# A change to a kernel

A Trainium2 kernel in raw Bass. Each change is traced through the code before it is run; then its result is given, and at the end why.

## The inputs

From the reference program:

~~~python
D_MODEL = 1024
BATCH = 1
SEQ = 256
DEPTH = 2
HEAD_DIM = 64
N_HEADS = D_MODEL // HEAD_DIM
SB_HEADS = N_HEADS // 2
NSA_HEADS = N_HEADS - SB_HEADS
NSA_KV_GROUPS = 2
FOX_HEADS = N_HEADS
CMP_LEN = 32
CMP_STRIDE = 16
SEL_LEN = 64
SEL_TOP = 16
WINDOW = 512
N_BRANCH = 3
Q_BLOCK = 128
ROPE_THETA = 500000.0
ROT_DIM = HEAD_DIM // 4
D_FF = 256 * ((8 * D_MODEL // 3 + 255) // 256)
CONV_WIDTH = 3
NORM_EPS = 1e-6
N_EVEN = (DEPTH + 1) // 2
N_ODD = DEPTH // 2
SB_W = SB_HEADS * HEAD_DIM
NSA_QW = NSA_HEADS * HEAD_DIM
NSA_KVW = NSA_KV_GROUPS * HEAD_DIM
EVEN_SPLITS = (SB_W, SB_W, SB_W, NSA_QW) + (NSA_KVW,) * 6 + (NSA_HEADS * N_BRANCH,)
EVEN_IN = sum(EVEN_SPLITS)
FOX_W = FOX_HEADS * HEAD_DIM
ODD_SPLITS = (FOX_W, FOX_W, FOX_W, FOX_HEADS)
ODD_IN = sum(ODD_SPLITS)
N_A_LAYERS = DEPTH // 2
N_B_LAYERS = DEPTH - N_A_LAYERS
D_FF_2 = 2816
A_HEADS = 8
A_KEY_DIM = 128
A_VAL_DIM = D_MODEL // A_HEADS
A_FORGET_DIM = A_HEADS * A_KEY_DIM
A_CHUNK = 64
B_GROUPS = 3
def setup_inputs(seed=0):
    out = dict(first_inputs(seed))
    for name, value in second_inputs(seed + 1).items():
        if name != "x":
            out[name + "_2"] = value
    return out
def setup_inputs(seed=0):
    import zlib
    import numpy as np
    out = dict(_drawn_inputs(seed))
    spreads = {}
    factors = {'ev_cmp_pos_k': 8.0, 'ffn_conv_b': 3.286, 'k_gain_2': 4.075, 'b_q_gain_2': 3.897}
    for name, (base, spread) in spreads.items():
        noise = np.random.default_rng([zlib.crc32(name.encode()), seed]).standard_normal(out[name].shape)
        drawn = base * np.exp(spread * noise) if base else spread * noise
        out[name] = jnp.asarray(drawn.astype(out[name].dtype))
    for name, factor in factors.items():
        out[name] = (out[name] * factor).astype(out[name].dtype)
    return out
~~~

## The kernel

This version passes the check below. Parts that the changes do not touch are left out, as marked.

~~~python
import math
from contextlib import ExitStack
import numpy as np
import concourse.bass as bass
from concourse import mybir
P = 128
T = 256
D = 1024
KT = D // P
DFF = 2816
CW = 256
NJ = DFF // CW
# ... lines 13 to 16 left out
N_CMP = 15
# ... lines 18 to 26 left out
PLAN = ("even", "conv0", "fox", "conv1", "glu0", "hgrn", "glu1", "kv", "glu2", "dilated", "glu3")
GAIN_ROW = {"even": 0, "fox": 8, "conv0": 16, "conv1": 24, "final": 32, "kv": 40, "glu0": 48, "hgrn": 56,
            "glu1": 64, "glu2": 72, "dilated": 80, "glu3": 88}
# ... lines 30 to 99 left out
def build(nc, A, out, plan=PLAN):
    ctx = ExitStack()
    with ctx:
# ... lines 103 to 105 left out
        def sem(name):
            return ctx.enter_context(nc.semaphore(name))
# ... lines 108 to 126 left out
        bank = [ctx.enter_context(nc.psum_tensor(f"bank{i}", [P, 512], F32)) for i in range(8)]
# ... lines 128 to 162 left out
        chunk_mul = sem("chunk_mul")
# ... lines 164 to 195 left out
        streams = {
# ... lines 197 to 204 left out
            "dilated": [cols("dq", CW * (4 * g + hg)) for hg in range(4) for g in range(3)]
# ... lines 206 to 209 left out
        def prep(block, y, after=None):
            nonlocal n_x, n_st, n_xg, n_sq
            r = {"y": y, "x0": n_x, "xg0": n_xg, "sq0": n_sq, "st": n_st, "kind": y if isinstance(y, str) else "add",
                 "after": after}
# ... lines 214 to 243 left out
        lo_by = []
        for b in plan:
            if b in ffn_in:
                lo_by += ["V"] * (3 * NJ)
            elif b == "kv":
                lo_by += ["V" if c % 2 == 0 or c == 1 else "P" for c in range(len(streams[b]))]
            elif b == "dilated":
                lo_by += ["V" for c in range(len(streams[b]))]
            elif b in ("even", "hgrn"):
                lo_by += ["V"] * len(streams[b])
            else:
                lo_by += ["P" if c % 3 == 2 and c > 2 else "V" for c in range(len(streams[b]))]
        lo_count = [lo_by[:n + 1].count(e) for n, e in enumerate(lo_by)]
# ... lines 257 to 259 left out
        assert len(lo_by) == len(words) == total_chunks
# ... lines 261 to 263 left out
        def wait_split(eng, n, it=None):
            if it is None:
                eng.wait_ge(lo_ok[lo_by[n]], lo_count[n])
            else:
                e = lo_by[n + CHUNKS_TURN]
                eng.wait_ge(lo_ok[e], PER_TURN[e] * it + (lo_count[n + CHUNKS_TURN] - PER_TURN[e]))
# ... lines 270 to 274 left out
        def split_lo(eng, ns, n, it=0):
            eng.wait_ge(hi_ok, n + 1 + CHUNKS_TURN * it)
            w = words[n]
            ns.tensor_tensor(lo[n % RING][:, 0:w], ring[n % RING][:, 0:w], hi[n % RING][:, 0:w].bitcast(F32),
                             ALU.subtract).then_inc(lo_ok[lo_by[n]], 1)
# ... lines 280 to 288 left out
        def lo_half(dve, i):
# ... lines 290 to 295 left out
            nc.vector.tensor_tensor(lo[0][:, o], ring[0][:, o], hi[0][:, o].bitcast(F32),
                                    ALU.subtract).then_inc(half_lo if i == 0 else lo_ok[lo_by[0]], 1)
# ... lines 298 to 301 left out
        def lo_until(dve, n):
            while done_lo[0] <= min(n, total_chunks - 1):
                if lo_by[done_lo[0]] == "V":
                    split_lo(dve, nc.vector, done_lo[0])
                done_lo[0] += 1
        def alpha(b):
            return 0.5 if b.startswith("glu") else 1.0
        before = {plan[i + 1] if i + 1 < len(plan) else "end": plan[i] for i in range(len(plan))}
        def slot(n, width=CW, of=None):
            return (ring if of is None else of)[n % RING][:, 0:KT * width].rearrange("p (k n) -> p k n", k=KT)
        def product(out_, lh, ll, rh, rl, start, stop, **kw):
            nc.tensor.matmul(out_, lh, rh, start=start, stop=False, **kw)
            nc.tensor.matmul(out_, lh, rl, start=False, stop=False, **kw)
            return nc.tensor.matmul(out_, ll, rh, start=False, stop=stop, **kw)
        soft_sem = {k: sem("soft_" + k) for k in ("qk", "masked", "max", "exp", "rec", "p", "turned", "pt", "pv", "oh", "o")}
        soft_total = dict.fromkeys(soft_sem, 0)
        class Soft:
            def __init__(self, units, ns, late, att, pt, nm, rr, copies, held=(), woven=False):
                self.woven = woven
                self.units, self.ns, self.late, self.att, self.pt, self.nm, self.rr = units, ns, late, att, pt, nm, rr
                self.lag = 2 if late else 1
                self.copies, self.held = copies, held
# ... lines 324 to 330 stand in the diff
                self.low_first = set()
                n, pairs = len(units), 1 + max(un["pair"] for un in units)
                gates = sum(un.get("gate") is not None for un in units)
                adds = {"qk": n * ns, "masked": 2 * n * ns, "max": 2 * n, "exp": 2 * n,
                        "rec": n + gates, "p": 2 * n, "turned": 2 * n * ns, "pt": 2 * n * ns,
                        "pv": n * ns, "oh": pairs - len(held), "o": pairs}
                self.base = {k: soft_total[k] for k in adds}
                for k, m in adds.items():
                    soft_total[k] += m
            def at(self, k, n):
                return soft_sem[k], self.base[k] + n
            def hook(self, where, eng_name, i, eng):
                if i in where[eng_name]:
                    where[eng_name][i](eng)
        def soft_bank(w, e):
            return bank[(2 * w + e) % 3]
        def soft_out(pair):
            return bank[6 + pair % 2][:, 0:T]
        def soft_pe(pe, s):
            U, ns = len(s.units), s.ns
            def scores(i, g):
# ... lines 352 to 354 left out
                w = i * ns + g
# ... lines 356 to 367 left out
            def turn(j, g):
                w = j * ns + g
# ... lines 370 to 382 left out
            def pv(w):
                u, g = divmod(w, ns)
# ... lines 385 to 397 left out
                for e in range(2):
                    last = nc.tensor.matmul(out[e][:, P:T], un["subs"][e][g]["v"][1], s.pt[w % 2][e][:, T:384], start=False,
                                            stop=un["last"] and g == ns - 1, skip_group_check=True)
                last.then_inc(soft_sem["pv"], 1)
            for i in range(U + s.lag):
                s.hook(s.before, "pe", i, pe)
                for g in range(ns):
# ... lines 405 to 410 left out
                    if i >= s.lag and (i not in s.exps_first or s.woven):
                        turn(i - s.lag, g)
                if i >= s.lag and i in s.exps_first and not s.woven:
                    for g in range(ns):
                        turn(i - s.lag, g)
                s.hook(s.after, "pe", i, pe)
            pv(U * ns - 1)
        def scaled(s, u, e):
            a, rr = s.att[u % s.nr][e], s.rr[:, 2 * (u % 4) + e, :]
            return [(a[:, :, c0:c1], a[:, :, c0:c1], rr[:, r:r + 1].unsqueeze(2).broadcast_to([P, s.ns, c1 - c0]))
                    for c0, c1, r in ((0, T, 3), (T, 384, 2))]
        def soft_pool(pool, s):
            for u in range(len(s.units)):
                pool.wait_ge(*s.at("rec", u + 1))
                for e in range(2):
# ... lines 426 to 431 stand in the diff
            def masks(i):
                un = s.units[i]
                if i >= s.nr and not s.woven:
                    dve.wait_ge(*s.at("turned", 2 * ns * (i - s.nr + 1)))
                a = s.att[i % s.nr]
                for g in range(ns):
                    w = i * ns + g
                    if s.woven and i >= 1 and g == ns - 1:
                        weights(i - 1)
                    if un.get("wait") is not None:
                        dve.wait_ge(*un["wait"][g])
                    dve.wait_ge(*s.at("qk", w + 1))
                    if i >= s.nr and s.woven:
                        dve.wait_ge(*s.at("turned", 2 * (w - s.nr * ns) + 2))
                    for e in range(2):
# ... lines 447 to 450 left out
                for e in range(2):
                    dve.wait_ge(*s.at("masked", 2 * ns * (i + 1) - 1 + e))
# ... lines 453 to 472 left out
            def pair_low(u):
# ... lines 474 to 476 left out
                if pair < len(s.held):
                    dve.wait_ge(*s.at("pv", ns * (u + 1)))
# ... lines 479 to 482 left out
                nc.vector.tensor_tensor(l, src, h.bitcast(F32), ALU.subtract).then_inc(soft_sem["o"], 1)
            lows = 0
            for i in range(U + (1 if s.late else 0)):
                s.hook(s.before, "dve", i, dve)
# ... lines 487 to 495 left out
                s.hook(s.mid, "dve", i, dve)
# ... lines 497 to 500 left out
                s.hook(s.after, "dve", i, dve)
            for u in range(lows, U):
                s.hook(s.tail, "dve", u, dve)
                pair_low(u)
        def soft_act(act, s):
            U, ns = len(s.units), s.ns
            def pair_out(u):
                un = s.units[u]
                if un["last"] and un["pair"] >= len(s.held):
                    act.wait_ge(*s.at("pv", ns * (u + 1)))
# ... lines 511 to 519 left out
            def turned(j, parts=None):
                for g in range(ns) if parts is None else parts:
                    w = j * ns + g
# ... lines 523 to 527 left out
            for i in range(U + s.lag):
                s.hook(s.before, "act", i, act)
                u, j = (i - 1 if s.late else i), i - s.lag
                if s.woven:
                    for g in range(ns):
                        s.hook({"act": s.part}, "act", (i, g), act)
# ... lines 534 to 537 left out
                    s.hook({"act": s.before_exps}, "act", i, act)
                    if i < U:
                        exps(i)
                    s.hook(s.mid, "act", i, act)
                    s.hook(s.after, "act", i, act)
# ... lines 543 to 545 left out
                if s.late:
                    s.hook(s.mid, "act", i, act)
                if j >= 0:
                    turned(j)
                if not s.late:
                    s.hook(s.mid, "act", i, act)
# ... lines 552 to 555 left out
                s.hook(s.after, "act", i, act)
# ... lines 557 to 682 left out
        def pe_ffn(pe, b):
            F, n = info[b]["ff0"], info[b]["c0"]
            ff_in(pe, 0, 0, n, F, first_xg(b))
            if info[b]["prep"]["after"] == "kv":
# ... lines 687 to 709 left out
        def last_of_conv(dve, j, par, F, A, conv, ub, rs2):
# ... lines 711 to 726 left out
            def low(e):
                dve.wait_ge(gh_ok, A + j + 1 + e)
                nc.vector.tensor_tensor(gl[:, par, e, :], ff_g[:, par, e, :], gh[:, par, e, :].bitcast(F32),
                                        ALU.subtract).then_inc(ff_act, 1)
# ... lines 731 to 737 left out
        def dve_ff_step(dve, b, j, par, F, first, conv, it=None):
# ... lines 739 to 744 left out
            elif not first:
                lo_until(dve, m + 3)
# ... lines 747 to 752 left out
            if conv is not None and not first and it is None and j == NJ - 1:
                last_of_conv(dve, j, par, F, A, conv, ub, rs2)
                lo_until(dve, m + (5 if b == "conv0" else 4))
# ... lines 756 to 759 left out
            else:
                lo_until(dve, m + (3 if first or par == 0 else 4))
# ... lines 762 to 779 left out
            if first:
                lo_until(dve, m + 4)
# ... lines 782 to 786 left out
            nc.vector.tensor_tensor(gl[:, par, :, :], ff_g[:, par, :, :], gh[:, par, :, :].bitcast(F32),
                                    ALU.subtract).then_inc(ff_act, 1)
            if it is not None:
                split_lo(dve, nc.vector, m + 5, it)
            elif not first:
                lo_until(dve, m + (5 if par or b == "conv0" else 4))
# ... lines 793 to 830 left out
        def ff_loop(eng, step, b, done, rescale=None):
# ... lines 832 to 837 left out
            if b == FINAL and rescale is not None:
                rescale(eng)
            with eng.Fori(0, LOOPED) as i:
                for s in range(2):
                    step(2 * i + (1 + s), (1 + s) % 2, F, False, conv, i)
            done[0] += CHUNKS_TURN * LOOPED
# ... lines 844 to 849 left out
        def dve_prep(dve, b, scale):
            r = info[b]["prep"]
            def low(i):
                dve.wait_ge(xh_new, r["xg0"] + i + 1)
                for e in range(2):
                    t = 2 * i + e
                    last = nc.vector.scalar_tensor_tensor(xl[:, t, :], x[:, t, :], gain_of(b, t),
                                                          xh[:, t, :].bitcast(F32), ALU.mult, ALU.subtract)
                last.then_inc(xg_new, 1)
            for i in range(4):
# ... lines 860 to 865 left out
                if r["kind"] == "add" and r["y"][i][0] == "c" and i < 3:
                    lo_until(dve, r["y"][i][1] + 2)
# ... lines 868 to 879 left out
            if b != "end":
                lo_until(dve, info[b]["c0"] + (2 if r["kind"] == "regain" else 1))
# ... lines 882 to 890 left out
            if b == FINAL:
                lo_until(dve, info[b]["c0"] + 2)
# ... lines 893 to 901 left out
            lo_until(dve, info[b]["c0"] + 3)
# ... lines 903 to 914 left out
        def y_bank_of(b, i):
            return bank[{"even": (3, 5, 6, 7), "fox": (3, 0, 1, 2), "hgrn": (1, 0, 2, 4),
                         "dilated": (3, 0, 1, 2)}.get(info[b]["prep"]["after"], (4, 5, 6, 7))[i]]
# ... lines 918 to 924 left out
        def outputs_in_xh(r):
            return r["kind"] == "add" and r["y"][0][0] == "c" and r["after"] not in ("even", "fox", "hgrn", "dilated")
# ... lines 927 to 932 left out
        def act_prep(act, b):
# ... lines 934 to 959 left out
            for i in range(4):
                nc.scalar.activation(sq[:, 2 * i:2 * i + 2, :], x[:, 2 * i:2 * i + 2, :], ACT.Square).then_inc(sq_new, 1)
            if b == FINAL:
                hi_until(act, info[b]["c0"] + 2)
                for t in range(KT):
                    nc.scalar.activation(fin_x2[:, t, :], x[:, t, :], ACT.Square,
# ... lines 966 to 975 left out
        def make_even():
# ... lines 977 to 986 left out
            RT = take(2, T)
# ... lines 988 to 994 left out
            CS, CP = take(16, 16), take(16, 16)
# ... lines 996 to 1080 left out
            def sb_low(dve, grp):
                for i in range(2):
                    p = 2 * grp + i
                    dve.wait_ge(sb_o, p + 1)
                    nc.vector.tensor_tensor(out_l[:, p, :], sb_bank(grp, 2 * i)[:, 0:T], out_h[:, p, :].bitcast(F32),
                                            ALU.subtract).then_inc(sb_ol, 1)
# ... lines 1087 to 1126 left out
            def dve_rope(dve, r):
# ... lines 1128 to 1130 left out
                nc.vector.scalar_tensor_tensor(RT[:, :, :], halves(bank[rot_bank[r]]), rope_scale[r], two(SINR[:, :]),
# ... lines 1132 to 1134 left out
                nc.vector.tensor_tensor(rope_dst[r], rope_dst[r], RT[:, :, :], ALU.add).then_inc(rope, 1)
# ... lines 1136 to 1187 left out
            cs, cp = CS[:, :, 0:N_CMP], CP[:, :, 0:N_CMP]
            def dve_cmp_scores(dve):
# ... lines 1190 to 1195 left out
                nc.vector.tensor_reduce(CM[:, :], cs, AXX, ALU.max).then_inc(c_v, 1)
                dve.wait_ge(c_v, 2)
                nc.vector.tensor_tensor(cs, cs, CM[:, :].unsqueeze(2).broadcast_to([P, 16, N_CMP]),
                                        ALU.subtract).then_inc(c_v, 1)
            def dve_cmp_weights(dve):
# ... lines 1201 to 1203 left out
                nc.vector.tensor_reduce(CD[:, :], cs, AXX, ALU.add).then_inc(c_v, 1)
# ... lines 1205 to 1215 left out
                nc.vector.tensor_tensor(cp, cs, CM[:, :].unsqueeze(2).broadcast_to([P, 16, N_CMP]),
                                        ALU.mult).then_inc(c_p, 1)
            def act_cmp_exps(act):
                act.wait_ge(c_v, 3)
                nc.scalar.activation(cs, cs, ACT.Exp).then_inc(c_e, 1)
# ... lines 1221 to 1246 left out
            def pe_round_piece(c, h, ks=range(KT)):
                def run(pe):
                    if (c, h) == (9, 0):
                        pe.wait_ge(cos_ok, 3)
                    elif h == 0:
                        pe.wait_ge(pj_fm, c - 6)
                    pe_half(pe, n0 + c, bank[3], "tm" if c == 11 else "fm", h, ks=ks)
                    if (c, h) == (9, 0):
                        pe_cmp_scores(pe)
                return run
# ... lines 1257 to 1281 left out
            soft.after["pe"] = {2: pe_turn_two, 3: pe_turn_third, 4: pe_turn_fourth, 8: pe_first_output}
            soft.turn_after = {1: (c_pt, 2), 3: (c_pt, 4)}
            def dve_first(dve):
                dve_rope(dve, 2)
                lo_until(dve, n0 + 11)
# ... lines 1287 to 1290 left out
            soft.after["dve"] = {1: dve_cmp_weights, 3: lambda dve: lo_until(dve, n0 + 12),
                                 6: lambda dve: lo_until(dve, n0 + 13)}
            def dve_behind_pairs(dve):
                sb_keep(dve, 1)
                lo_until(dve, n0 + 14)
# ... lines 1296 to 1305 left out
            soft.after["act"] = {2: lambda act: hi_until(act, n0 + 12), 5: lambda act: hi_until(act, n0 + 13),
                                 7: lambda act: act_evict(act, 11), 8: lambda act: sb_abs(act, 1, range(3)), 9: act_second_abs}
            def pe_part(pe):
# ... lines 1309 to 1362 left out
            def dve_part(dve):
                lo_until(dve, n0 + 3)
                dve_evict(dve, 0)
                dve_evict(dve, 1)
                lo_until(dve, n0 + 4)
                dve.wait_ge(pos_t, 1)
                nc.vector.tensor_copy(PEK[:, :, :], bank[6][:, 0:64].rearrange("p (i l) -> p i l", i=2)).then_inc(pos_ok, 1)
                lo_until(dve, n0 + 5)
# ... lines 1371 to 1375 left out
                lo_until(dve, n0 + 6)
# ... lines 1377 to 1390 left out
                lo_until(dve, n0 + 7)
                dve_rope(dve, 0)
                sb_low(dve, 0)
                lo_until(dve, n0 + 9)
# ... lines 1395 to 1402 left out
                lo_until(dve, n0 + 10)
# ... lines 1404 to 1406 left out
                lo_until(dve, n0 + 15)
            def act_part(act):
# ... lines 1409 to 1438 left out
            return {"pe": pe_part, "dve": dve_part, "act": act_part, "dve_ahead": dve_ahead}
        def make_fox():
# ... lines 1441 to 1488 left out
            def pe_early(i):
                def run(pe):
                    if i % 2 == 0:
                        pe.wait_ge(pj_fm, 3 + i)
                        pe.wait_ge(pj_tm, 1 + i // 2)
                    if i in early:
                        pe.wait_ge(*of_chunk(early[i] - 1))
                        pe_project(pe, early[i])
                return run
            def pe_mid(i):
                def run(pe):
                    pe.wait_ge(*of_chunk(mid[i] - 1))
                    pe_project(pe, mid[i])
                return run
            def take_chunk(eng, until, c, kind, project):
                until(eng, n0 + c + 2)
                if (group_of(c)[1] == 2) == kind:
                    project(eng, c, bank_of(c))
            def out_part(c, h, ks):
                def run(pe):
                    if h == 0 and 0 in ks:
                        pe.wait_ge(*(of_chunk(12) if c == 0 else soft.at("masked", 16)))
                    pe_part_of(pe, n0 + 13 + c, bank[(3, 0, 1, 2)[c]], h, ks, lambda k: pe.wait_ge(*soft.at("o", k + 1)),
                               (out_h, out_l))
                return run
            def out_parts(*parts):
                def run(pe):
                    for part in parts:
                        out_part(*part)(pe)
                return run
# ... lines 1519 to 1521 left out
            for where, chunks in ((soft.before, early), (soft.mid, mid)):
                where["dve"] = {i: lambda dve, c=c: take_chunk(dve, lo_until, c, False, dve_project) for i, c in chunks.items()}
                where["act"] = {i: lambda act, c=c: take_chunk(act, hi_until, c, True, act_project) for i, c in chunks.items()}
            soft.before["dve"][6] = lambda dve: lo_until(dve, n0 + 15)
            soft.before["act"][6] = lambda act: hi_until(act, n0 + 15)
            soft.after["pe"] = {6: out_parts((0, 0, range(2)), (0, 1, range(2))),
                                7: out_parts((0, 0, (2, 3)), (0, 1, (2, 3)), (1, 0, range(4)), (1, 1, range(4))),
                                8: out_parts(*[(c, h, (4, 5)) for c, h in first_two])}
            def pe_part(pe):
# ... lines 1531 to 1545 left out
            def dve_part(dve):
# ... lines 1547 to 1551 left out
                lo_until(dve, n0 + 3)
                dve_project(dve, 1, bank[1])
                dve.wait_ge(f_abs, 3)
                nc.vector.scalar_tensor_tensor(LF[0:16, :], LF[0:16, :], 0.0, AB[0:16, :], ALU.min,
                                               ALU.subtract).then_inc(f_dve, 1)
# ... lines 1557 to 1559 left out
                lo_until(dve, n0 + 4)
                dve_project(dve, 2, bank[2])
                lo_until(dve, n0 + 5)
                dve.wait_ge(cum_hi, 1)
                nc.vector.tensor_tensor(cum_r[32:48, :], bank[4][32:48, 0:T], cum_r[32:48, :].bitcast(F32),
                                        ALU.subtract).then_inc(cum_ok, 1)
                dve.wait_ge(const_in, 16)
                soft_dve(dve, soft)
            def act_part(act):
# ... lines 1569 to 1589 left out
            return {"pe": pe_part, "dve": dve_part, "act": act_part, "act_ahead": act_ahead}
        def make_hgrn():
# ... lines 1592 to 1732 left out
            def act_square(act, p):
                act.wait_ge(o_mm, p + 1)
                nc.scalar.activation(OSQ[:, 2 * (p % 2):2 * (p % 2) + 2, :], halves(out_bank(p)), ACT.Square).then_inc(o_sq, 1)
# ... lines 1736 to 1757 left out
            def dve_low(dve, p):
                dve.wait_ge(o_h, p + 1)
                two = slice(2 * p, 2 * p + 2)
                nc.vector.tensor_tensor(out_l[:, two, :], OT[:, 2 * (p % 2):2 * (p % 2) + 2, :], out_h[:, two, :].bitcast(F32),
                                        ALU.subtract).then_inc(o_l, 1)
# ... lines 1763 to 1770 left out
            def pe_part(pe):
# ... lines 1772 to 1801 left out
            def dve_part(dve):
# ... lines 1803 to 1819 left out
                nc.vector.tensor_tensor(LB[:, :], vecs[:, ROW_LB:ROW_LB + 8], vecs[:, ROW_LB + 8:ROW_LB + 16],
                                        ALU.subtract).then_inc(lb_d, 1)
# ... lines 1822 to 1824 left out
                lo_until(dve, n0 + 2)
                for c in range(4):
                    evac(c)
                    lo_until(dve, n0 + c + 3)
# ... lines 1829 to 1832 left out
                lo_until(dve, n0 + 7)
# ... lines 1834 to 1844 left out
                for i in range(20):
# ... lines 1846 to 1850 left out
                    if h == 0:
                        lo_until(dve, n0 + c + 2)
# ... lines 1853 to 1860 left out
                lo_until(dve, n0 + 18)
# ... lines 1862 to 1869 left out
            def act_part(act):
# ... lines 1871 to 1924 left out
            return {"pe": pe_part, "dve": dve_part, "act": act_part, "act_ahead": act_ahead}
# ... lines 1926 to 1932 left out
        def make_kv():
            top[0] = F0
            tmp_sq, tmp_r = [take(2, T) for _ in range(2)], [take(2, T) for _ in range(2)]
            sq_ok, low_ok, blk_ok = sem("kv_sq"), sem("kv_low"), sem("kv_blk")
# ... lines 1937 to 1939 left out
            lin, sqr, mean_ok, log_ok, rec_ok, done = (sem("kv_" + k) for k in ("lin", "sqr", "mean", "log", "rec", "done"))
# ... lines 1941 to 1945 left out
            def pe_part(pe):
                for c in range(24):
                    k, value = divmod(c, 2)
                    if c >= 4 and not value:
                        pe.wait_ge(lin, k - 1)
# ... lines 1951 to 1954 left out
                    def mean(k=k):
                        if k == 0:
                            pe.wait_ge(blk_ok, 1)
                        pe.wait_ge(low_ok, k + 1)
# ... lines 1959 to 1980 left out
                                pe.wait_ge(small_in, 16 * 3)
                            pe.wait_ge(log_ok, k)
                            nc.tensor.matmul(rel_bank(g)[0:16, 0:384], RB[0:32, 16 * g:16 * g + 16],
                                             HOT[0:32, g, :], start=True, stop=True).then_inc(rel_mm, 1)
                pe.wait_ge(v_ok, 5)
                pe.wait_ge(lin, 12)
                pe.wait_ge(rel_ok, 3)
            def pe_late(pe):
                pe.wait_ge(v_ok, 6)
                pe.wait_ge(log_ok, 12)
            def scale_keys(dve, k):
                two = DK[:, 2 * k:2 * k + 2, :]
                dve.wait_ge(rec_ok, k + 1)
                gain = vecs[:, ROW_KG + k // 4:ROW_KG + k // 4 + 1]
                nc.vector.scalar_tensor_tensor(two, two, gain, tmp_r[k % 2], ALU.mult, ALU.mult).then_inc(done, 1)
# ... lines 1996 to 2002 stand in the diff
                                            ALU.mult).then_inc(lin, 1)
                    dve.wait_ge(lin, k + 1)
                    nc.vector.tensor_tensor(tmp_sq[k % 2], two, two, ALU.mult).then_inc(sq_ok, 1)
                    dve.wait_ge(sq_ok, k + 1)
                    dve.wait_ge(sqr, k + 1)
                    nc.vector.tensor_tensor(gl[:, k % 2], tmp_sq[k % 2], gh[:, k % 2].bitcast(F32), ALU.subtract).then_inc(low_ok, 1)
                    lo_until(dve, n0 + 2 * k + 3)
                    if k < 11:
                        scale_keys(dve, k)
                    if 6 <= k < 9:
                        g = k - 6
                        dve.wait_ge(small_in, 16 * 3)
                        dve.wait_ge(rel_mm, g + 1)
                        nc.vector.tensor_tensor(RV[0:16, g, :], rel_bank(g)[0:16, 0:384], RM[0:16, g, :],
                                                ALU.add).then_inc(rel_ok, 1)
                lo_until(dve, n0 + 25)
            def root(act, k):
                act.wait_ge(mean_ok, k + 1)
                if k >= 2:
                    act.wait_ge(done, k - 1)
# ... lines 2023 to 2036 left out
            def dve_late(dve):
                scale_keys(dve, 11)
                dve.wait_ge(done, 12)
# ... lines 2040 to 2044 left out
            def act_part(act):
# ... lines 2046 to 2051 left out
                for k in range(12):
                    hi_until(act, n0 + 2 * k + 2)
                    act.wait_ge(lin, k + 1)
                    if k >= 2:
                        act.wait_ge(mean_ok, k - 1)
                    nc.scalar.activation(gh[:, k % 2], DK[:, 2 * k:2 * k + 2, :], ACT.Square).then_inc(sqr, 1)
                    hi_until(act, n0 + 2 * k + 3)
                    if k < 11:
                        finish(act, k)
                    if k == 9:
                        act.wait_ge(rel_ok, 3)
                        act.dma_start(rel_rows.rearrange("h (g u) -> h g u", g=3), RV[0:16, :, :]).then_inc(rel_sent, 16)
                act.wait_ge(rel_sent, 16)
            return {"pe": pe_part, "dve": dve_part, "act": act_part, "pe_late": pe_late, "act_late": act_late,
                    "dve_late": dve_late, "act_ahead": act_ahead}
        def make_dilated():
            top[0] = F0
            DQ = take(2, 6, T)
            rt_at = top[0]
# ... lines 2071 to 2077 stand in the diff
            NM, RR, QG = take(8, 2), take(8, 4), take(3)
            n0, st = info["dilated"]["c0"], info["dilated"]["st"]
            lin, sqr, mean_ok, log_ok, rec_ok, done = (sem("dl_" + k) for k in ("lin", "sqr", "mean", "log", "rec", "done"))
            rel_in, qg_ok = [sem(f"dl_rel_in{g}") for g in range(3)], sem("dl_qg")
            out_h, out_l = dk_r[:, 0:8, :], dk_r[:, 8:16, :]
            def copies(p, y):
                h, l, y3 = out_h[:, p:p + 1, :], out_l[:, p:p + 1, :], y.unsqueeze(1)
                return turned_round(h)[:, 0], turned_round(l)[:, 0], y3.rearrange("p e (a b) -> p e a b", a=2)[:, 0]
            units = []
            for p in range(8):
                units.append({"pair": p, "first": True, "last": True,
                              "ready": [(done, 3 * (p // 2) + g + 1) for g in range(3)], "wait": [(rel_in[g], 32 * (p + 1)) for g in range(3)],
                              "subs": [[{"q": DQ[pb:pb + DH, p // 2 % 2, 2 * g + p % 2, :], "k": DK[pb:pb + DH, 8 * g + p, :],
                                         "v": [DV[:, t, g * D + (2 * p + e) * DH:g * D + (2 * p + e + 1) * DH]
# ... lines 2092 to 2098 stand in the diff
                return bank[(0, 1, 2, 3, 6)[c] if c < 5 else 4 if c in (7, 10) else 3]
            def mean_bank(c):
                hg, g = divmod(c, 3)
                return bank[3 if hg else (4, 5, 7)[g]]
            def queries(c):
# ... lines 2104 to 2110 stand in the diff
                nc.tensor.matmul(mean_bank(c)[:, :], block_r, flat(low_r[:, c % 3]), start=False, stop=True).then_inc(mean_ok, 1)
            def half(c, h):
                def run(pe):
                    if h == 0 and c >= 5:
                        if c not in (7, 10):
                            pe.wait_ge(lin, {5: 4, 8: 7, 11: 10}.get(c, c))
                        if c in (6, 9):
                            pe.wait_ge(log_ok, c)
                        if c == 10:
                            pe.wait_ge(*soft.at("pt", 12))
                    pe_half(pe, n0 + c, bank_of(c), "fm", h)
                return run
            def project(pe, c):
                for h in range(2):
                    half(c, h)(pe)
            def take_out(dve, c, lows=True):
                if lows:
                    lo_until(dve, n0 + c + 2)
                dve.wait_ge(chunk_mul, n0 + c + 1)
                if c >= 6:
                    dve.wait_ge(*soft.at("qk", 3 * (2 * (c // 3) - 2)))
                d2, B, r2 = (turned_round(queries(c)),
                             *(v.rearrange("p e (a b) -> p e a b", a=2) for v in (
# ... lines 2134 to 2165 stand in the diff
                act.wait_ge(mean_ok, c + 1)
                nc.scalar.activation(RT[c % 3], mean_bank(c)[:, :].rearrange("p (e t) -> p e t", e=2), ACT.Ln,
                                     bias=eps_c[:, :]).then_inc(log_ok, 1)
            def roots(act, hg):
                for c in range(3 * hg, 3 * hg + 3):
                    act.wait_ge(log_ok, c + 1)
                    nc.scalar.activation(RT[c % 3], RT[c % 3], ACT.Exp, scale=-0.5).then_inc(rec_ok, 1)
            def biases_in(sp, p):
                if p == 0:
                    sp.wait_ge(rel_sent, 16)
                    sp.wait_ge(lin, 1)
                for g in range(3):
                    if p >= 1:
                        sp.wait_ge(*soft.at("masked", 6 * (p - 1) + 2 * g + 2))
                    for lo, n, u0 in ((0, T, 0), (T, P, P)):
                        src = bass.AP(tensor=rel_rows.tensor, offset=2 * p * 1152 + 384 * g + u0, ap=[[1, P], [1152, 2], [1, n]])
                        sp.dma_start(REL[:, 2 * g:2 * g + 2, lo:lo + n], src).then_inc(rel_in[g], 16)
            def sp_part(sp, c):
                for p in {5: [0], 8: [1], 10: [2], 12: [3], 13: [4], 15: [5, 6, 7]}.get(c, []):
                    biases_in(sp, p)
            def dve_mid(i):
                def run(dve):
                    if i in normed:
# ... lines 2189 to 2201 stand in the diff
                def run(act):
                    if i == 0:
                        squares(act, 4, False)
                        hi_until(act, n0 + 7)
                    for c in at_end[i]:
                        squares(act, c)
                return run
            def out_part(c, h, ks):
                def run(pe):
                    if 0 < c and h == 0 and 0 in ks:
                        pe.wait_ge(*soft.at("masked", 48))
                    if c == 0 and h == 0 and 0 in ks:
                        pe.wait_ge(log_ok, 12)
                    pe_part_of(pe, n0 + 12 + c, bank[(3, 0, 1, 2)[c]], h, ks, lambda k: pe.wait_ge(*soft.at("o", k + 1)),
                               (out_h, out_l))
                return run
            def out_parts(*parts):
                def run(pe):
                    for part in parts:
                        out_part(*part)(pe)
                return run
            def end_of(i):
                def run(pe):
                    for c in at_end[i]:
                        project(pe, c)
                return run
            first_two = [(c, h) for c in range(2) for h in range(2)]
            soft.step = ({(i, g): lambda pe, c=3 * hg + g: mean(pe, c) for i, hg in normed.items() for g in range(3)}
                         | {(9, 1): out_part(2, 0, range(3)), (9, 2): out_part(2, 0, range(3, 6))})
            soft.after["pe"] = ({i: end_of(i) for i in at_end}
                                | {5: out_parts((0, 0, range(2)), (0, 1, range(2)), (0, 0, (2,)), (0, 1, (2,))), 6: out_parts((0, 0, (3,)), (0, 1, (3,))),
                                   7: out_parts((1, 0, range(4)), (1, 1, range(4)), *[(c, h, (4,)) for c, h in first_two]),
                                   8: out_parts(*[(c, h, (5,)) for c, h in first_two])})
            soft.mid["dve"] = {i: dve_mid(i) for i in range(6)}
            soft.low_first = {5, 6, 7}
            soft.turn_after = {0: (lin, 8), 2: (lin, 11)}
            soft.before["dve"] = {6: lambda dve: lo_until(dve, n0 + 14)}
# ... lines 2239 to 2244 stand in the diff
                pe_stats(pe, "dilated")
                half(1, 1)(pe)
                project(pe, 2)
                half(3, 0)(pe)
                for c in range(3):
                    mean(pe, c)
                half(3, 1)(pe)
                project(pe, 4)
                soft_pe(pe, soft)
                out_parts(*[(c, h, (k,)) for k in (6, 7) for c, h in first_two], (2, 0, (6, 7)), (2, 1, range(8)))(pe)
                for h in range(2):
                    pe_half(pe, n0 + 15, bank[2], "fm", h, acts=(out_h, out_l))
# ... lines 2257 to 2274 stand in the diff
                for c in range(3):
                    squares(act, c)
                for c in range(3):
                    log_of(act, c)
# ... lines 2279 to 2285 stand in the diff
        @block.sync
        def _(sp):
            w0 = W[streams[plan[0]][0][1]]
            for i in range(2):
                sp.dma_start(x[:, 4 * i:4 * i + 4, :], A["x"][:, 4 * i:4 * i + 4, :]).then_inc(x_in[i], 16)
                half = slice(i * HALF, (i + 1) * HALF)
                sp.dma_start(ring[0][:, half], w0[0:P, half]).then_inc(half_in if i == 0 else chunk_in[0], 16)
            def free(n, it=None):
                if it is not None or n >= RING:
                    wait_split(sp, n - RING, it)
            def load(n, w, c, it=None):
                free(n, it)
                src = w[bass.ds(c * P, P), :] if it is not None else w[c * P:(c + 1) * P, :]
                sp.dma_start(ring[n % RING][:, :], src).then_inc(chunk_in[n % RING], 16)
            def load_narrow(n, w, width):
                free(n)
                sp.dma_start(ring[n % RING][:, 0:KT * width], w).then_inc(chunk_in[n % RING], 16)
            for b in plan:
                n = info[b]["c0"]
                if b in ffn_in:
# ... lines 2306 to 2315 left out
                    with sp.Fori(1, LOOPED) as i:
# ... lines 2317 to 2319 left out
                else:
                    for c, (_, w, c0, width) in enumerate(streams[b]):
# ... lines 2322 to 2327 left out
                        if b in parts and "sp" in parts[b]:
                            parts[b]["sp"](sp, c)
            for i in range(4):
                sp.wait_ge(x_new, info["end"]["prep"]["x0"] + i + 1)
                sp.dma_start(out[:, 2 * i:2 * i + 2, :], x[:, 2 * i:2 * i + 2, :]).then_inc(out_sent, 16)
            sp.wait_ge(out_sent, 16 * 4)
# ... lines 2334 to 2344 left out
                if pos > 0 and plan[pos - 1] == "kv":
                    parts["kv"]["act_late"](act)
                if pos == 0:
                    act.wait_ge(conv_in, 16)
                if b in ffn_in and pos + 1 < len(plan) and "act_ahead" in parts.get(plan[pos + 1], {}):
                    parts[plan[pos + 1]]["act_ahead"](act)
                if b in ffn_in:
                    ff_loop(act, lambda *a: act_ff_step(act, b, *a), b, done_hi)
                elif b in parts:
                    parts[b]["act"](act)
            act_prep(act, "end")
        @block.gpsimd
        def _(pool):
            for b in plan:
                n = info[b]["c0"]
                if b in ffn_in:
# ... lines 2361 to 2367 stand in the diff
        @block.tensor
        def _(pe):
            pe.wait_ge(first_in, 16)
            pe.wait_ge(const_set, 3)
            for b in plan:
                if b in ffn_in:
                    pe_ffn(pe, b)
                else:
                    parts[b]["pe"](pe)
        @block.vector
        def _(dve):
            nc.vector.memset(one_c[:, :], 1.0).then_inc(ff_read, 2)
            nc.vector.memset(eps_c[:, :], EPS).then_inc(const_set, 1)
            nc.vector.memset(mean_d[:, :], 1.0 / D).then_inc(const_set, 1)
            nc.vector.memset(zero16[:, :], 0.0).then_inc(const_set, 1)
            nc.vector.memset(eps_sq[:, :], EPS * EPS).then_inc(const_set, 1)
# ... lines 2384 to 2459 left out
~~~

## The check

Each version is built for the chip and then run in the instruction-level simulator with its race detector on. The run must end, and the outputs must be finite and agree with the reference within bounds. A version can fail by a data race, a semaphore race, a deadlock, NaN or inf, wrong values, a read of memory that it has not written, or a refusal by the build. The simulator fills memory that was never written with NaN and refuses most reads of bytes that still belong to an earlier tile.

## Change 1, to the kernel above

~~~diff
--- before.py
+++ after.py
@@ -324,7 +324,7 @@
                 self.nr = len(att)
                 self.before = {"pe": {}, "dve": {}, "act": {}}
                 self.mid = {"pe": {}, "dve": {}, "act": {}}
-                self.after = {"pe": {}, "dve": {}, "act": {}}
+                self.after = {"pe": {}, "dve": {}, "act": {}, "pool": {}}
                 self.tail = {"dve": {}}
                 self.turn_after, self.step, self.exps_first = {}, {}, set(range(len(units) + 1))
                 self.part, self.before_exps = {}, {}
@@ -426,6 +426,7 @@
                     for out, exps, r in scaled(s, u, e):
                         last = nc.gpsimd.tensor_tensor(out, exps, r, ALU.mult)
                     last.then_inc(soft_sem["p"], 1)
+                s.hook(s.after, "pool", u, pool)
         def soft_dve(dve, s):
             U, ns = len(s.units), s.ns
             nrec = [0]
@@ -1996,7 +1997,6 @@
             def dve_part(dve):
                 rs2 = rs_b[:, :].unsqueeze(1).broadcast_to([P, 2, T])
                 for k in range(12):
-                    lo_until(dve, n0 + 2 * k + 2)
                     dve.wait_ge(chunk_mul, n0 + 2 * k + 1)
                     two = DK[:, 2 * k:2 * k + 2, :]
                     nc.vector.tensor_tensor(two, bank[2 * k % 4][:, :].rearrange("p (e t) -> p e t", e=2), rs2,
@@ -2071,7 +2071,7 @@
             RT = [take(2, T) for _ in range(3)]
             low_r = nc.alloc_sbuf_tensor_at("low_r", [P, 3, 2, T], F32R, offset=arena_at + 4 * rt_at)
             high_r = [gh[:, 0], gh[:, 1], gl[:, 0]]
-            sq_ok, hi_sq, low_ok = sem("dl_sq"), sem("dl_hi_sq"), sem("dl_low")
+            sq_ok, low_ok = sem("dl_sq"), sem("dl_low")
             att = [[take(3, 384) for _ in range(2)] for _ in range(2)]
             pt = [[take(384) for _ in range(2)] for _ in range(2)]
             REL = take(6, 384)
@@ -2092,7 +2092,6 @@
                                                for t in range(2)],
                                          "add": REL[:, 2 * g + e, :]} for g in range(3)] for e, pb in enumerate((0, DH))]})
             soft = Soft(units, 3, True, att, pt, NM, RR, copies, (), True)
-            EARLY = 12
             at_end = {0: (5,), 1: (6, 7), 2: (8,), 3: (9, 10), 4: (11,)}
             normed = {1: 1, 3: 2, 5: 3}
             def bank_of(c):
@@ -2104,7 +2103,7 @@
                 hg, g = divmod(c, 3)
                 return DQ[:, hg % 2, 2 * g:2 * g + 2, :]
             def mean(pe, c):
-                pe.wait_ge(low_ok, c + 1 if c < 3 else c // 3 * 3 + 3)
+                pe.wait_ge(low_ok, c + 1)
                 if c >= 3 and c % 3:
                     pe.wait_ge(log_ok, c)
                 nc.tensor.matmul(mean_bank(c)[:, :], block_r, flat(high_r[c % 3]), start=True, stop=False)
@@ -2134,32 +2133,25 @@
                                  bank_of(c)[:, :].rearrange("p (e t) -> p e t", e=2),
                                  rs_b[:, :].unsqueeze(1).broadcast_to([P, 2, T]))))
                 nc.vector.tensor_tensor(d2, B, r2, ALU.mult).then_inc(lin, 1)
-            def square(dve, c):
+            def square(eng, ns, c):
                 if c >= 3:
-                    dve.wait_ge(done, 3 * (c // 3))
-                dve.wait_ge(lin, c + 1)
-                nc.vector.tensor_tensor(RT[c % 3], queries(c), queries(c), ALU.mult).then_inc(sq_ok, 1)
-                if c >= EARLY:
-                    dve.wait_ge(sq_ok, c + 1)
-                    nc.vector.tensor_copy(high_r[c % 3], RT[c % 3]).then_inc(hi_sq, 1)
-            def square_low(dve, c):
-                dve.wait_ge(sq_ok, c + 1)
-                if c < EARLY:
-                    dve.wait_ge(sqr, c + 1)
-                else:
-                    dve.wait_ge(hi_sq, c - EARLY + 1)
-                nc.vector.tensor_tensor(low_r[:, c % 3], RT[c % 3], high_r[c % 3].bitcast(F32), ALU.subtract).then_inc(low_ok, 1)
+                    eng.wait_ge(done, 3 * (c // 3))
+                eng.wait_ge(lin, c + 1)
+                ns.tensor_tensor(RT[c % 3], queries(c), queries(c), ALU.mult).then_inc(sq_ok, 1)
+            def square_low(eng, ns, c):
+                eng.wait_ge(sq_ok, c + 1)
+                eng.wait_ge(sqr, c + 1)
+                ns.tensor_tensor(low_r[:, c % 3], RT[c % 3], high_r[c % 3].bitcast(F32), ALU.subtract).then_inc(low_ok, 1)
             def norms(dve, hg):
                 for g in range(3):
                     q2 = queries(3 * hg + g)
                     dve.wait_ge(rec_ok, 3 * hg + g + 1)
                     nc.vector.scalar_tensor_tensor(q2, q2, QG[:, g:g + 1], RT[g], ALU.mult, ALU.mult).then_inc(done, 1)
             def squares(act, c, highs=True):
-                if c < EARLY:
-                    act.wait_ge(lin, c + 1)
-                    if c >= 3:
-                        act.wait_ge(done, 3 * (c // 3))
-                    nc.scalar.activation(high_r[c % 3], queries(c), ACT.Square).then_inc(sqr, 1)
+                act.wait_ge(lin, c + 1)
+                if c >= 3:
+                    act.wait_ge(done, 3 * (c // 3))
+                nc.scalar.activation(high_r[c % 3], queries(c), ACT.Square).then_inc(sqr, 1)
                 if highs:
                     hi_until(act, n0 + c + 3)
             def log_of(act, c):
@@ -2189,13 +2181,9 @@
                         norms(dve, normed[i])
                     if i == 0:
                         take_out(dve, 4, False)
-                        square(dve, 4)
-                        square_low(dve, 4)
                         lo_until(dve, n0 + 6)
                     for c in at_end.get(i, ()):
                         take_out(dve, c, i > 0)
-                        square(dve, c)
-                        square_low(dve, c)
                         lo_until(dve, n0 + c + 2)
                 return run
             def act_mid(i):
@@ -2239,6 +2227,16 @@
             soft.part = {(i, g): lambda act, c=3 * hg + g: log_of(act, c) for i, hg in normed.items() for g in range(3)}
             soft.before_exps = {i: lambda act, hg=hg: roots(act, hg) for i, hg in normed.items()}
             soft.mid["act"] = {i: act_mid(i) for i in at_end}
+            def pool_squares(*cs):
+                def run(pool):
+                    for c in cs:
+                        square(pool, nc.gpsimd, c)
+                        square_low(pool, nc.gpsimd, c)
+                return run
+            soft.after["pool"] = {0: pool_squares(6, 7), 1: pool_squares(8), 2: pool_squares(9, 10), 3: pool_squares(11)}
+            def pool_part(pool):
+                pool_squares(3, 4, 5)(pool)
+                soft_pool(pool, soft)
             def pe_part(pe):
                 pe_first_chunk(pe, "dilated", bank_of(0))
                 half(1, 0)(pe)
@@ -2257,18 +2255,16 @@
             def dve_part(dve):
                 for c in range(2):
                     take_out(dve, c)
-                    square(dve, c)
+                    square(dve, nc.vector, c)
                 for c in range(2):
-                    square_low(dve, c)
+                    square_low(dve, nc.vector, c)
                 take_out(dve, 2)
-                square(dve, 2)
-                square_low(dve, 2)
+                square(dve, nc.vector, 2)
+                square_low(dve, nc.vector, 2)
                 take_out(dve, 3)
                 nc.vector.tensor_scalar(QG[:, :], vecs[:, ROW_QG:ROW_QG + 3], DH ** -0.5, None, ALU.mult).then_inc(qg_ok, 1)
                 dve.wait_ge(qg_ok, 1)
                 norms(dve, 0)
-                square(dve, 3)
-                square_low(dve, 3)
                 soft_dve(dve, soft)
             def act_part(act):
                 act.wait_ge(rs_new, st)
@@ -2279,7 +2275,7 @@
                 roots(act, 0)
                 squares(act, 3)
                 soft_act(act, soft)
-            return {"pe": pe_part, "dve": dve_part, "act": act_part, "sp": sp_part, "pool": lambda pool: soft_pool(pool, soft)}
+            return {"pe": pe_part, "dve": dve_part, "act": act_part, "sp": sp_part, "pool": pool_part}
         makers = {"even": make_even, "fox": make_fox, "hgrn": make_hgrn, "kv": make_kv, "dilated": make_dilated}
         parts = {b: makers[b]() for b in plan if b in makers}
         block = ctx.enter_context(nc.Block())
@@ -2361,7 +2357,7 @@
                     continue
                 if b in parts:
                     for c in range(n, n + len(streams[b])):
-                        if lo_by[c] == "P":
+                        if lo_by[c] == "P" and b != "dilated":
                             split_lo(pool, nc.gpsimd, c)
                     if "pool" in parts[b]:
                         parts[b]["pool"](pool)
~~~

### Trace

1. The diff, in order.
- `Soft.after` gains `"pool": {}`.
- `soft_pool` calls the `after` hook per unit.
- kv `dve_part` loses `lo_until(dve, n0 + 2 * k + 2)`.
- `hi_sq` and `EARLY` go.
- `mean` waits `low_ok` `c + 1`, formerly the whole group's count for c >= 3. It touches bank 3, `high_r` and `low_r`.
- `square` and `square_low` take an engine (RT, `low_r`, `sq_ok`, `low_ok`); `squares` loses a branch.
- `dve_mid` and `dve_part` lose squares 3 to 11.
- Pool gains squares 3, 4, 5 up front, then 6, 7 / 8 / 9, 10 / 11 behind units 0 to 3.
- The Pool split loop skips dilated.

2. Hook and dictionary. Every `Soft` has `after["pool"]`, an empty dictionary in other blocks. Closed.

3. The kv removal. At trip k DVE needs `chunk_mul` n0+2k+1, hence lo of chunk 2k. Trip k-1 ran `lo_until(dve, n0 + 2 * k + 1)`, which covers it. At k=0 `dve_prep` ran `lo_until(dve, info[b]["c0"] + 3)`. At k=5 lo through n0+11 is issued before chunk 10 is awaited. `scale_keys(5)` comes after `lo_until(n0+13)`, as before. At k=11 the final `lo_until(dve, n0 + 25)` remains. No printed wait is starved.

4. Split loop and `EARLY`. `lo_by` is all "V" for dilated, so the added condition changes nothing. `EARLY = 12` with c at most 11 made its other branch dead; dropping `hi_sq` removes no live wait.

5. Operands on Pool. DQ, RT, `low_r`, `high_r` (gh, gl) are in SBUF; the Trainium skill's PSUM page bars GpSimd only from PSUM. Writing an F32R low by Pool is the form `split_lo` has. `low_r` sits at `rt_at`, over RT, so `square_low` is in place; `square_low` waits `sq_ok` c+1 first, and the write stays in its own partitions. RT of c=3 is rewritten after `done` 3, when `norms(dve, 0)` has read RT.

6. Two engines now increment `sq_ok` and `low_ok`: DVE for c 0 to 2, Pool for 3 to 11. Could Pool's count stand in for DVE's? Pool's c=3 waits `done` 3, which needs `rec_ok`, `log_ok`, `mean_ok` and so `low_ok` 3. The DVE increments all precede. Closed.

7. Could Pool block the softmax?
- Squares 4 and 5 need `take_out` 4 and 5 in `dve_mid(0)` and `squares` in `act_mid(0)`; neither waits for Pool's weights.
- Unit 0: `p`, then squares 6, 7, needing `done` 6 from `norms(dve, 1)` in `dve_mid(1)`. That needs means 3 to 5, fed by squares Pool finished earlier.
- Unit 1: then square 8, from trip 2, where PE turns unit 0 only.
- Unit 2: then squares 9, 10, from trip 3; `half(10)` waits `pt` 12, units 0 and 1, whose `p` is already out.
- Unit 3: then square 11, from trip 4, where PE turns unit 2.

No cycle appears in the printed lines.

8. DQ reuse. `norms` rewrites a query chunk after `rec_ok`, which follows `mean_ok` and Pool's `low_ok`, hence Pool's read. `take_out(9)` waits `qk` 12, whose scores needed `done` for group 1. Ordered.

9. The `mean` wait and its bank. `bank_of(c)` gives bank 3 for c = 3, 5, 6, 8, 9, 11, and `mean_bank(c)` gives bank 3 for every c >= 3. Which line keeps mean 3 off bank 3 until chunk 5 has been taken out?
- PE: `at_end[0] = (5,)`, so `end_of(0)` projects chunk 5 into bank 3 after trip 0. Then `soft.step` at (1, 0) runs `mean(pe, 3)`, with `start=True` into `bank[3][:, :]`.
- DVE: `take_out(dve, 5, ...)` reads bank 3 in `dve_mid(0)` and increments `lin` to 6.

Formerly mean 3 waited `low_ok` 6. Low 5 followed square 5, which waited `lin` 6, so the old wait implied that bank 3 had been read.

Now it waits `low_ok` 4. That count comes from Pool's c=3, which needs `done` 3, `lin` 4 and `sqr` 4, all produced before the softmax or at its start. Nothing there depends on chunk 5's matmuls or its `take_out`. The second wait, `if c >= 3 and c % 3`, is skipped for c=3.

10. Other orders that might stand between. `scores(1, 0)` has w=3 and uses `soft_bank` 0 and 1, last used by w=1 (e=1) and w=2 (e=0). Freeing those takes masks of unit 0, which DVE issues ahead of `dve_mid(0)`; `take_out(5)` comes later, since chunk 5 is projected only after unit 0's scores. `ready` for unit 1 is `done` 1 to 3. `turn_after[0] = (lin, 8)` belongs to unit 0's turn, at PE trip 2 with lag 2. None reaches `lin` 6 before step (1, 0). The lines that place the step inside the g loop are left out, but for g=0 no printed wait covers it.

11. The same at the next group. `end_of(2)` projects chunk 8 into bank 3, and mean 6 at (3, 0) used to wait `low_ok` 9, implying `lin` 9. It now waits 7, met by Pool's square 6 from trip 1's data. `turn_after` asks `lin` 8, then `lin` 11 only at unit 2's turn, trip 4. For mean 9 at (5, 0), `low_ok` 10 replaces 12; chunk 11 in bank 3 needs `lin` 12, and `lin` 11 does not give that.

12. What the overlap does. PE has just finished chunk 5's matmuls when mean 3 may be issued, while DVE must still see `chunk_mul`, then read the bank. TensorE writes and VectorE reads on one bank and quadrant at once are, by the Trainium skill's PSUM page, a collision; if the mean lands first, chunk 5's queries are lost too.

13. Weighing. The Pool move holds together in its semaphores, buffers and order. The shortened `low_ok` wait in `mean` dropped the only printed edge from `take_out(5)`, `take_out(8)` and `take_out(11)` to the next mean on bank 3. The race is missing order, met first at mean 3; wrong queries would only follow from it. The forecast is a data race on PSUM bank 3, with the residual doubt in the left-out lines of `soft_pe`.

Verdict before the run: it fails with a data race (chance of passing: 11 in 100).

### Result

The version failed with a data race.

~~~text
PsumBankConflict: PSUM bank conflict (core 0): DVE READ(bank3) and the earlier PE WRITE(bank3) both use PSUM bank 3, partitions 0-31, and nothing orders them: the earlier instruction is PE instruction #12354 and engine DVE is only synchronized with PE instructions through #12348.
Prior Instruction I-12134 :  PE Matmult out=[dt.float32@bank3_set:[[512, 128], [1, 512]]] in=[dt.float32r@low_r_50_set:[[1536, 128], [1, 512]], dt.float32r@cum_r_set:[[256, 128], [1, 128]]] start_tensor_calc=False stop_tensor_calc=True tile_size=(128, 128) tile_position=(0, 0)  update:S[dl_mean]++1
Current Instruction I-16088 : DVE TensorTensor wait:S[chunk_mul]>=248 out=[dt.float32@arena_set+14975:[[25396, 128], [128, 4], [-1, 128]]] in=[dt.float32@bank3_set:[[512, 128], [1, 512]], dt.float32@rs_b_set:[[256, 128], [0, 2], [1, 256]]] op=AluOpType.mult  update:S[dl_lin]++1
~~~

## Trying a fix

Step 9 found it: the message's low_r matmul updating dl_mean is the mean, and the DVE read behind chunk_mul 248 that updates dl_lin is take_out. A repair can supply lin 6, and by step 11 lin 9 and lin 12, before means 3, 6 and 9.

~~~diff
--- before.py
+++ after.py
@@ -2104,4 +2104,6 @@
                 return DQ[:, hg % 2, 2 * g:2 * g + 2, :]
             def mean(pe, c):
+                if c >= 3 and c % 3 == 0:
+                    pe.wait_ge(lin, c + 3)
                 pe.wait_ge(low_ok, c + 1)
                 if c >= 3 and c % 3:
~~~

Waiting for lin c + 3 orders means 3, 6 and 9 behind the reads of chunks 5, 8 and 11; the later means of each group follow in PE order. The old low_ok counts already implied these lin counts at the same steps, so no new cycle should arise, and the finer low_ok wait and the Pool squares stay. The residual risk is a second fault in the Pool move, behind lines left out, that this race hid. Chance of passing: 86 in 100.

The patched version passed the check.

The run confirms that the added wait closes this race and that no second fault stood behind it in the check; the patched version was not run on a chip. It cures the fault: the counts 6, 9 and 12 are those that `take_out` of chunks 5, 8 and 11 leaves. It gives up only the chance of these means starting before those reads. The message shows one pair, so the need for the waits at means 6 and 9 rests on the printed code, with lines of `soft_pe` left out.

## Why change 1 failed

The deciding rule is bank ownership, and it comes from the code: `mean` may write bank 3 only after `take_out` has read the chunk that stood there. Before the change the group's full `low_ok` count protected it, because `square_low` followed `square` of the same chunk, which waits for the `lin` of its `take_out`. The squares on Pool keep that wait, so the full count would still have protected the bank; the shorter count is what removed the order.

A chip could be harmed: the Trainium skill's PSUM page makes a simultaneous TensorE write and VectorE read of one bank and quadrant a collision with wrong data.

The trace in hindsight. The forecast was right, and by the real cause. Step 9 decided it, and it holds: `low_ok` 4 depends on neither chunk 5's matmuls nor its `take_out`, while the old count of 6 implied `lin` 6. Step 11 extends it rightly to means 6 and 9. Step 10 rested partly on left-out lines of `soft_pe`, as the trace said; the message settles that no hidden wait orders this pair. The patched version passed with the Pool move, the kv removal and the in-place `low_r` write all kept, as steps 3 and 5 to 8 expected.

To carry over. When a wait count is shortened, whether or not its producer moves to another engine, list what the old count implied through the producer's own waits and its engine's program order, such as a PSUM bank having been read. Each of these that later code on another engine still needs must be ordered by the new count, by another wait or by an explicit drain.
